# A change to a kernel

A Trainium2 kernel in Tile for eight cores. Each change is traced through the code before it is run; then its result is given, and at the end why.

## The inputs

From the reference program:

~~~python
D_MODEL = 2048
BATCH = 1
SEQ = 512
DEPTH = 1
N_META = 16
D_MIX = D_MODEL
ATTN_WIDTH = D_MIX // 2
MLSTM_WIDTH = D_MIX - ATTN_WIDTH
ATTN_HEAD_DIM = 64
ATTN_HEADS = ATTN_WIDTH // (2 * ATTN_HEAD_DIM)
ATTN_V_DIM = 2 * ATTN_HEAD_DIM
ROPE_THETA = 10000.0
Q_BLOCK = 128
PAD_LEN = Q_BLOCK - N_META
MLSTM_HEADS = 4
MLSTM_V_DIM = MLSTM_WIDTH // MLSTM_HEADS
MLSTM_QK_DIM = MLSTM_V_DIM // 2
MLSTM_CHUNK = 64
CONV_WIDTH = 4
FORGET_BIAS_INIT = 3.0
PEER_HEADS = 8
PEER_N_KEYS = 128
PEER_N_EXPERTS = PEER_N_KEYS * PEER_N_KEYS
PEER_SUB_DIM = 128
PEER_KEY_DIM = 2 * PEER_SUB_DIM
PEER_TOPK = 16
PEER_TOK_BLOCK = 128
EPS = 1e-6
NEG = -1e30
IN_SIZES = (
    ATTN_HEADS * 2 * ATTN_HEAD_DIM,
    ATTN_HEADS * 2 * ATTN_HEAD_DIM,
    ATTN_HEADS * ATTN_V_DIM,
    MLSTM_HEADS * MLSTM_QK_DIM,
    MLSTM_HEADS * MLSTM_QK_DIM,
    MLSTM_HEADS * MLSTM_V_DIM,
    MLSTM_HEADS * MLSTM_V_DIM,
    MLSTM_HEADS,
    MLSTM_HEADS,
)
IN_COLS = sum(IN_SIZES)
def setup_float32(seed: int = 0) -> dict:
    key = jax.random.key(0)
    ks = jax.random.split(key, 18)
    f32 = jnp.float32
    nrm = lambda k, shape, scale: scale * jax.random.normal(k, shape, f32)
    return {
        'x': nrm(ks[0], (BATCH, SEQ, D_MODEL), 1.0),
        'meta_tokens': nrm(ks[1], (N_META, D_MODEL), 1.0),
        'norm_mix_w': 1.0 + nrm(ks[2], (DEPTH, D_MODEL), 0.02),
        'w_in': nrm(ks[3], (DEPTH, D_MODEL, IN_COLS), D_MODEL ** -0.5),
        'attn_lambda_qk': nrm(ks[4], (DEPTH, 4, ATTN_HEAD_DIM), 0.1),
        'attn_subln_w': 1.0 + nrm(ks[5], (DEPTH, ATTN_V_DIM), 0.02),
        'mlstm_conv_w': nrm(ks[6], (DEPTH, CONV_WIDTH, 2 * MLSTM_HEADS * MLSTM_QK_DIM), CONV_WIDTH ** -0.5),
        'mlstm_conv_b': nrm(ks[7], (DEPTH, 2 * MLSTM_HEADS * MLSTM_QK_DIM), 0.02),
        'mlstm_i_b': nrm(ks[8], (DEPTH, MLSTM_HEADS), 0.1),
        'mlstm_f_b': FORGET_BIAS_INIT + nrm(ks[9], (DEPTH, MLSTM_HEADS), 0.5),
        'mlstm_norm_w': 1.0 + nrm(ks[10], (DEPTH, MLSTM_WIDTH), 0.02),
        'w_out': nrm(ks[11], (DEPTH, D_MIX, D_MODEL), D_MIX ** -0.5),
        'norm_ffn_w': 1.0 + nrm(ks[12], (DEPTH, D_MODEL), 0.02),
        'peer_w_q': nrm(ks[13], (DEPTH, D_MODEL, PEER_HEADS * PEER_KEY_DIM), D_MODEL ** -0.5),
        'peer_sub_keys': nrm(ks[14], (DEPTH, PEER_HEADS, 2, PEER_N_KEYS, PEER_SUB_DIM), PEER_SUB_DIM ** -0.5),
        'peer_u': nrm(ks[15], (DEPTH, PEER_N_EXPERTS, D_MODEL), D_MODEL ** -0.5),
        'peer_v': nrm(ks[16], (DEPTH, PEER_N_EXPERTS, D_MODEL), D_MODEL ** -0.5),
        'norm_final_w': 1.0 + nrm(ks[17], (D_MODEL,), 0.02),
    }
def setup_float32(seed=0):
    import zlib
    import numpy as np
    out = dict(_drawn_inputs(seed))
    spreads = {}
    factors = {'norm_mix_w': 2.743,
     'attn_lambda_qk': 8.0,
     'attn_subln_w': 5.126,
     'mlstm_conv_b': 8.0,
     'mlstm_i_b': 64.0,
     'mlstm_norm_w': 8.0,
     'norm_ffn_w': 8.0,
     'peer_w_q': 6.42,
     'peer_sub_keys': 6.43,
     'peer_u': 7.066,
     'peer_v': 6.408,
     'norm_final_w': 8.004}
    for name, (base, spread) in spreads.items():
        noise = np.random.default_rng([zlib.crc32(name.encode()), seed]).standard_normal(out[name].shape)
        drawn = base * np.exp(spread * noise) if base else spread * noise
        out[name] = __import__('jax').numpy.asarray(drawn.astype(out[name].dtype))
    for name, factor in factors.items():
        out[name] = (out[name] * factor).astype(out[name].dtype)
    return out
def setup_inputs():
    return {k: jnp.asarray(v).astype(jnp.bfloat16) for k, v in setup_float32(0).items()}
~~~

## The kernel

This version passes the check below. Parts that the changes do not touch are left out, as marked.

~~~python
import math
import ml_dtypes
import numpy as np
import concourse.bass as bass
import concourse.tile as tile
from concourse import mybir
from concourse.kernels.custom_comms.mesh import (
    tile_mesh_allgather_device,
    tile_mesh_alltoall_device,
    tile_mesh_reducescatter_device,
)
F = mybir.dt.float32
B = mybir.dt.bfloat16
H = mybir.dt.float16
U32 = mybir.dt.uint32
AF = mybir.ActivationFunctionType
ALU = mybir.AluOpType
AX = mybir.AxisListType
RG = [list(range(8))]
EPS = 1e-6
ALL = ("core_a", "core_b", "hbm")
def input_shard_spec():
    return {
        "peer_w_q": (None, None, ALL),
        "peer_sub_keys": (None, ALL, None, None, None),
        "peer_u": (None, ALL, None),
        "peer_v": (None, ALL, None),
        "mlstm_norm_w": (None, ALL),
        "mlstm_i_b": (None, ("core_a", "core_b")),
        "mlstm_f_b": (None, ("core_a", "core_b")),
    }
def _tables():
# ... lines 33 to 46 left out
    lut = np.tile(np.arange(16, dtype=np.float32)[None, :], (16, 1)).reshape(1, 256).repeat(128, 0)
# ... lines 48 to 50 left out
def kernel(tc, ins, outs, dbg=None):
    nc = tc.nc
    te, ve, se, ge, sy = nc.tensor, nc.vector, nc.scalar, nc.gpsimd, nc.sync
# ... lines 54 to 56 left out
    x1d = nc.dram_tensor("x1d", [64, 2048], H)
    pid = nc.partition_id()
    hd = pid // 2
    AO, BO, CO = 0, 65536, 131072
    NB = {"z": 3, "tp": 2, "at": 3}
    with (
        tc.tile_pool(name="big", bufs=1) as big,
        tc.tile_pool(name="ps", bufs=1, space=bass.MemoryType.PSUM) as psp,
    ):
        cnt = [0]
        def sb(name, shape, dt, off):
            cnt[0] += 1
            return big.tile(list(shape), dt, name=name, offset=off, tag=f"{name}_{cnt[0]}")
        def ps(kind, dt=F):
            n = 512 if dt == F else 1024
            cnt[0] += 1
            return psp.tile([128, n], dt, name=f"ps{cnt[0]}", tag=kind, bufs=NB[kind])
        alt = [0]
        def acc():
            alt[0] += 1
            return ps("z" if alt[0] % 2 else "at")
        cur = [0]
        def bump(name, shape, dt):
            n = int(np.prod(shape[1:])) * mybir.dt.size(dt)
            n = (n + 31) // 32 * 32
            t = sb(name, shape, dt, cur[0])
            cur[0] += n
            return t
        def rsqrt(dst, src, scale):
            se.activation(dst, src, AF.Sqrt, bias=epsT[0:dst.shape[0]], scale=scale)
            ve.reciprocal(dst, dst)
        C2 = CO + 12288
        TOP = 212800
        PERS = TOP - 4608
# ... lines 91 to 94 left out
        blk = bump("blk", [128, 128], F)
        onesF = bump("onesF", [128, 128], F)
        onesB = bump("onesB", [128, 128], B)
        vT = bump("vT", [128, 48], F)
        cmB = bump("cmB", [128, 128], B)
        lut = bump("lut", [128, 256], F)
# ... lines 101 to 104 left out
        def tiny(name, n, dt=F):
            return bump(name, [128, n], dt)
        winQ = sb("winQ", [128, 16, 256], B, AO)
        xlo = sb("xlo", [128, 16, 528], H, AO + 8192)
        winM = sb("winM", [128, 16, 256], B, AO + 25088)
        winG = sb("winG", [128, 16, 2], B, AO + 33280)
        xhi = sb("xhi", [128, 16, 528], H, AO + 33344)
        winN = sb("winN", [128, 16, 384], B, AO + 50240)
        diag = [sb(f"dg{i}", [128, 4, 128], H, AO + 62528 + 1024 * i) for i in range(2)]
        lamt = sb("lamt", [128, 256], B, AO + 64576)
        xnp = [sb(f"xn{p}", [128, 4, 512], B, BO + 4096 * p) for p in range(4)]
        xm = sb("xm", [16, 2048], B, BO + 16384)
        vecA = sb("vecA", [16, 128], B, BO + 20480)
        vec = sb("vec", [48, 128], B, BO + 20736)
        ftmp = sb("ftmp", [128, 128], F, BO + 21248)
        xmt = sb("xmt", [128, 16, 16], F, BO + 21760)
        cur[0] = C2
        rsbc = bump("rsbc", [128, 528], F)
        rcos = bump("rcos", [128, 528], F)
        rsin = bump("rsin", [128, 528], F)
        rotm = bump("rotm", [128, 128], F)
        zr = [bump(f"zr{i}", [128, 528], F) for i in range(2)]
        ra = bump("ra", [128, 528], F)
        cmT = bump("cmT", [128, 128], F)
        mpre = [bump(f"mpre{i}", [128, 532], H) for i in range(2)]
        qr = bump("qr", [128, 528], F)
        kr = bump("kr", [128, 528], F)
        Z2 = bump("Z2", [2, 528], F)
        rowS = bump("rowS", [1, 528], F)
        rowM = sb("rowM", [1, 528], F, C2 + 4224)
        rowI = sb("rowI", [1, 528], F, AO + 4096)
        rowC = sb("rowC", [1, 528], F, C2 + 2112)
        vmhi = bump("vmhi", [128, 5, 258], H)
        vmlo = bump("vmlo", [128, 5, 256], H)
        osig = bump("osig", [128, 4, 128], F)
        subw = bump("subw", [128, 128], F)
        subB = bump("subB", [128, 128], B)
        mnw = bump("mnw", [128, 128], B)
        m16 = [bump(f"m16{i}", [128, 528], H) for i in range(2)]
        Pt = [bump(f"P{i}", [128, 2, 528], H) for i in range(2)]
        At = [bump(f"A{i}", [128, 528], H) for i in range(4)]
        ATt = [bump(f"AT{i}", [128, 5, 128], H) for i in range(2)]
        Wt = [bump(f"W{i}", [128, 512], F) for i in range(2)]
        dgm = bump("dgm", [128, 4, 128], F)
        SW = bump("SW", [128, 5, 512], H)
        mix = bump("mix", [128, 4, 260], F)
        junk = bump("junk", [128, 512], B)
        gb = bump("gb", [1, 4], F)
        gbB = bump("gbB", [1, 4], B)
        ssqp = bump("ssqp", [128, 5, 4], F)
        rs5 = tiny("rs5", 8)
        nrs = tiny("nrs", 8)
        ccol = tiny("ccol", 8)
        emt = tiny("emt", 4)
        lam = tiny("lam", 4)
        ssa = tiny("ssa", 4)
        mxs = [[tiny(f"mx{t}{c}", 4) for c in range(2)] for t in range(4)]
        Zs = [tiny(f"Z{t}", 8) for t in range(4)]
# ... lines 163 to 171 left out
        for p in range(4):
            sy.dma_start(xnp[p][:], x3[:, :, p * 512:(p + 1) * 512])
            kk = slice(p * 4, p * 4 + 4)
            sy.dma_start(winQ[:, kk, 0:128], w2[:, kk, bass.ds(pid * 128, 128)])
            sy.dma_start(winQ[:, kk, 128:256], w2[:, kk, bass.ds(1024 + pid * 128, 128)])
# ... lines 177 to 203 left out
        pv = ps("tp", B)
# ... lines 205 to 219 left out
        def xtrans(k):
            p, kk = divmod(k, 4)
            px = ps("tp", B)
            for t in range(4):
                te.transpose(px[:, t * 128:t * 128 + 128], xnp[p][:, t, kk * 128:(kk + 1) * 128], identB[:])
            se.activation(xhi[:, k, 16:528], px[:, 0:512], AF.Copy, scale=vT[:, k:k + 1])
            ve.scalar_tensor_tensor(xlo[:, k, 16:528], px[:, 0:512], vT[:, k:k + 1], xhi[:, k, 16:528], ALU.mult, ALU.subtract)
            t = kk
            se.activation(junk[:], xnp[p][:, t], AF.Square, accum_out=ssqp[:, t, p:p + 1])
# ... lines 229 to 238 left out
        pv = ps("tp", B)
        te.transpose(pv[:, 0:26], vec[0:26, :], identB[0:26, 0:26])
        ve.tensor_copy(vT[:, 16:42], pv[:, 0:26])
        pxm = ps("tp", B)
# ... lines 243 to 266 left out
        pb, pb2 = ps("tp"), ps("tp")
# ... lines 268 to 276 left out
        prm = ps("tp")
# ... lines 278 to 300 left out
        def scores(t):
            nx = (t + 1) * 128
            P, Z = Pt[t % 2], Zs[t]
            segs = [(0, 16 + nx)] if t < 3 else [(0, 400), (400, 528)]
            banks = {}
            def raw(c):
                cs = slice(c * 64, c * 64 + 64)
                for si in reversed(range(len(segs))):
                    lo, hi = segs[si]
                    banks[c, si] = ps("at")
                    te.matmul(banks[c, si][:, 0:hi - lo], qr[cs, 16 + t * 128:144 + t * 128], kr[cs, lo:hi], start=True, stop=si != len(segs) - 1)
            def soft(c):
                mx = mxs[t][c]
                last = len(segs) - 1
                n = segs[last][1] - segs[last][0]
                te.matmul(banks[c, last][:, n - 128:n], identB[:], cmB[:], start=False, stop=True)
                for si, (lo, hi) in enumerate(segs):
                    ve.tensor_reduce(mx[:, si:si + 1], banks[c, si][:, 0:hi - lo], AX.X, ALU.max)
                if last:
                    ve.tensor_tensor(mx[:, 0:1], mx[:, 0:1], mx[:, 1:2], ALU.max)
                ve.tensor_scalar(mx[:, 2:3], mx[:, 0:1], -0.125, None, ALU.mult)
                for si, (lo, hi) in enumerate(segs):
                    se.activation(P[:, c, lo:hi], banks[c, si][:, 0:hi - lo], AF.Exp, bias=mx[:, 2:3], scale=0.125,
                                  accum_out=Z[:, 2 * c + si:2 * c + si + 1])
                if last:
                    ve.tensor_tensor(Z[:, 2 * c:2 * c + 1], Z[:, 2 * c:2 * c + 1], Z[:, 2 * c + 1:2 * c + 2], ALU.add)
            if t < 3:
                raw(0)
                raw(1)
                soft(0)
                soft(1)
            else:
                for c in range(2):
                    raw(c)
                    soft(c)
            rz, A_ = rzs[t], At[t]
            ve.reciprocal(rz[:], Z[:, 0:4:2])
            ve.tensor_tensor(rz[:, 1:2], rz[:, 1:2], neglam, ALU.mult)
            n = 144 + t * 128
            ve.tensor_scalar(P[:, 1, 0:n], P[:, 1, 0:n], rz[:, 1:2], None, ALU.mult)
            ve.scalar_tensor_tensor(A_[:, 0:n], P[:, 0, 0:n], rz[:, 0:1], P[:, 1, 0:n], ALU.mult, ALU.add)
        po = []
        def atrans(t):
            A_, AT = At[t], ATt[t % 2]
            pt = ps("tp", H)
            te.transpose(pt[:, 512:640], A_[:, 0:128], identH[:])
            for j in range(t + 1):
                te.transpose(pt[:, j * 128:(j + 1) * 128], A_[:, 16 + j * 128:144 + j * 128], identH[:])
            se.copy(AT[0:16, 4], pt[0:16, 512:640])
            se.copy(AT[:, 0:t + 1], pt[:, 0:t * 128 + 128].rearrange("p (j q) -> p j q", q=128))
        def pvmm(t):
            if not po:
                po.append(ps("z"))
            ts_ = slice(t * 128, (t + 1) * 128)
            AT = ATt[t % 2]
            for n_, j in enumerate([4] + list(range(t + 1))):
                te.matmul(po[0][:, ts_], AT[:, j], vmhi[:, j, 0:128], start=n_ == 0, stop=False)
                te.matmul(po[0][:, ts_], AT[:, j], vmlo[:, j, 0:128], start=False, stop=n_ == t + 1)
            se.activation(junk[:, 0:128], po[0][:, ts_], AF.Square, accum_out=ssa[:, t:t + 1])
        def ztile(off):
            a, b = ps("z"), ps("tp")
            for k in range(16):
                te.matmul(a[:], winM[:, k, off:off + 128], xhi[:, k, 16:528], start=k == 0, stop=k == 15)
            for k in range(16):
                te.matmul(b[:, 0:16], winM[:, k, off:off + 128], xhi[:, k, 0:16], start=k == 0, stop=k == 15)
            return a, b
        def conv(i):
            sgm = zr[i]
            a = ps("z")
            for j in range(4):
                te.matmul(a[:], diag[i][:, j], mpre[i][:, 16 + j:528 + j], start=j == 0, stop=j == 3)
            bias = vT[:, 40 + i:41 + i]
            if i:
                b = ps("tp")
                for j in range(4):
                    te.matmul(b[:, 0:16], diag[i][:, j], mpre[i][:, j:16 + j], start=j == 0, stop=j == 3)
                se.activation(sgm[:, 0:16], b[:, 0:16], AF.Sigmoid, bias=bias)
                ve.scalar_tensor_tensor(m16[i][:, 0:16], b[:, 0:16], bias, sgm[:, 0:16], ALU.add, ALU.mult)
            se.activation(sgm[:, 16:528], a[:], AF.Sigmoid, bias=bias)
            ve.scalar_tensor_tensor(m16[i][:, 16:528], a[:], bias, sgm[:, 16:528], ALU.add, ALU.mult)
        def mevac(i, a, b):
            mp = mpre[i]
            ve.tensor_tensor(mp[:, 19:531], a[:], rsbc[:, 16:528], ALU.mult)
            ve.tensor_tensor(mp[:, 3:19], b[:, 0:16], rsbc[:, 0:16], ALU.mult)
        def nmm(t):
            a = ps("z")
            w = slice(0, 128) if t == 4 else slice(16 + t * 128, 144 + t * 128)
            nn = 256 if t == 4 else 384
            for k in range(16):
                te.matmul(a[:, 0:nn], xhi[:, k, w], winN[:, k, 0:nn], start=k == 0, stop=k == 15)
            n = 16 if t == 4 else 128
            rr = rs5[0:n, t:t + 1]
            se.activation(vmhi[0:n, t, 0:256], a[0:n, 0:256], AF.Copy, scale=rr)
            ve.scalar_tensor_tensor(vmlo[0:n, t], a[0:n, 0:256], rr, vmhi[0:n, t, 0:256], ALU.mult, ALU.subtract)
            if t < 4:
                se.activation(osig[:, t], a[:, 256:384], AF.Exp, scale=nrs[:, t:t + 1])
                ve.tensor_scalar(osig[:, t], osig[:, t], 1.0, None, ALU.add)
                ve.reciprocal(osig[:, t], osig[:, t])
                ve.tensor_tensor(osig[:, t], osig[:, t], mnw[:], ALU.mult)
        def swtile(st):
            ns, c0 = (16, 0) if st == 4 else (128, st * 128)
            N = 512 - c0
            W = Wt[st % 2]
            bias = ccol[0:ns, st:st + 1]
            if st == 4:
                se.activation(W[0:16, :], Mb[0:16, :], AF.Exp, bias=bias)
            else:
                se.activation(W[:, 0:128], dgm[:, st], AF.Exp, bias=bias)
                if N > 128:
                    se.activation(W[:, 128:N], Mb[:, c0 + 128:512], AF.Exp, bias=bias)
            pq = ps("at")
            kcol = slice(0, 128) if st == 4 else slice(16 + c0, 144 + c0)
            te.matmul(pq[:, 0:N], m16[1][:, kcol], m16[0][:, 16 + c0:528], start=True, stop=True)
            ve.scalar_tensor_tensor(SW[0:ns, st, c0:512], pq[0:ns, 0:N], 128.0 ** -0.5, W[0:ns, 0:N], ALU.mult, ALU.mult)
        def numer(t):
            pn = ps("at")
            ts_ = slice(t * 128, (t + 1) * 128)
            for n_, s in enumerate([4] + list(range(t + 1))):
                te.matmul(pn[:, 0:129], SW[:, s, ts_], vmhi[:, s, 128:257], start=n_ == 0, stop=False)
                te.matmul(pn[:, 0:128], SW[:, s, ts_], vmlo[:, s, 128:256], start=False, stop=n_ == t + 1)
            den = dens[t]
            ve.tensor_scalar(den[:], pn[:, 128:129], -1.0, emt[:, t:t + 1], ALU.mult, ALU.max)
            ve.tensor_tensor(den[:], den[:], pn[:, 128:129], ALU.max)
            ve.reciprocal(den[:], den[:])
            se.activation(junk[:, 128:256], pn[:, 0:128], AF.Square, scale=den[:], accum_out=mix[:, t, 256:257])
            ve.scalar_tensor_tensor(mix[:, t, 128:256], pn[:, 0:128], den[:], osig[:, t], ALU.mult, ALU.mult)
        for i in range(2):
            for j in range(4):
                ve.tensor_scalar(diag[i][:, j], identF[:], vT[:, 32 + 4 * i + j:33 + 4 * i + j], None, ALU.mult)
        ve.tensor_scalar(nrs[:, 0:4], rs5[:, 0:4], -1.0, None, ALU.mult)
        ve.tensor_scalar(subw[:], subB[:], 0.8, None, ALU.mult)
        l4 = lamt[:].rearrange("p (a b d) -> p a b d", a=2, b=2)
        lprod = ftmp[:].rearrange("p (a d) -> p a d", a=2)
        ve.tensor_tensor(lprod, l4[:, :, 0], l4[:, :, 1], ALU.mult)
        ve.tensor_reduce(lam[:, 0:2], lprod, AX.X, ALU.add)
        se.activation(lam[:, 0:2], lam[:, 0:2], AF.Exp)
        ve.tensor_tensor(lam[:, 2:3], lam[:, 1:2], lam[:, 0:1], ALU.subtract)
        ve.tensor_scalar(neglam, lam[:, 2:3], -0.2, None, ALU.add)
        mqa = ztile(0)
        mevac(0, *mqa)
        mka = ztile(128)
        mevac(1, *mka)
        scores(0)
        ve.tensor_tensor_scan(rowM[:], onesF[0:1, 0:1].to_broadcast([1, 528]), rowS[:], 0.0, ALU.mult, ALU.add)
        ve.scalar_tensor_tensor(rowC[:], Z2[0:1, :], gb[:, 0:1], rowM[:], ALU.add, ALU.add)
        ve.tensor_tensor_scan(rowI[:], rowC[:], rowC[:], -3.0e38, ALU.max, ALU.max)
        ve.tensor_tensor(rowS[:], rowM[:], rowI[:], ALU.subtract)
        ve.tensor_scalar(rowM[:], rowI[:], -1.0, None, ALU.mult)
        nmm(4)
        scores(1)
        conv(0)
        conv(1)
        nmm(0)
        scores(2)
        pc = ps("tp")
        one1 = onesF[0:1, 0:1]
        for t in range(4):
            sl = slice(16 + t * 128, 144 + t * 128)
            te.matmul(pc[:, t:t + 1], rowC[:, sl], one1, start=True, stop=True)
            te.matmul(pc[:, 5 + t:6 + t], rowS[:, sl], one1, start=True, stop=True)
        te.matmul(pc[0:16, 4:5], rowC[:, 0:16], one1, start=True, stop=True)
        Mb = ps("z")
        te.matmul(Mb[:], onesF[0:1, :], rowM[:, 16:528], start=True, stop=True)
        ve.tensor_copy(ccol[:, 0:4], pc[:, 0:4])
        ve.tensor_copy(ccol[0:16, 4:5], pc[0:16, 4:5])
        ve.tensor_scalar(emt[:], pc[:, 5:9], 85.0, None, ALU.min)
        ve.tensor_tensor(dgm[:], Mb[:].rearrange("p (j t) -> p j t", j=4), cmT[:, None, :].to_broadcast([128, 4, 128]), ALU.add)
        se.activation(emt[:], emt[:], AF.Exp)
        for st in (4, 0, 1, 2, 3):
            swtile(st)
        nmm(1)
        scores(3)
        atrans(0)
        pvmm(0)
        numer(0)
        nmm(2)
        atrans(1)
        pvmm(1)
        numer(1)
        nmm(3)
        se.activation(lam[:, 0:1], osig[:, 3, 0:1], AF.Sqrt)
        atrans(2)
        pvmm(2)
        numer(2)
        atrans(3)
        pvmm(3)
        numer(3)
        rsqrt(ssa[:], ssa[:], 1.0 / 128)
        for t in range(4):
            ve.scalar_tensor_tensor(mix[:, t, 0:128], po[0][:, t * 128:(t + 1) * 128], ssa[:, t:t + 1], subw[:], ALU.mult, ALU.mult)
        wout = [sb(f"wout{k}", [128, 2048], B, BO + 4096 * k) for k in range(16)]
        wo = ins["w_out"][0].rearrange("(k p) c -> k p c", p=128)
        for k in list(range(7, 16)) + list(range(7)):
            sy.dma_start(wout[k][:], wo[k])
        uT = [sb(f"uT{e}", [128, 16, 128], B, AO + 4096 * e) for e in range(16)]
        u3 = ins["peer_u"][0].rearrange("(e p) d -> e p d", p=128)
        uss = {}
        def uload(e):
            off = AO + 36864 + 4096 * (e - 6) if 6 <= e < 13 else CO + 4096 * (e % 3)
            us = sb(f"us{e}", [128, 2048], B, off)
            sy.dma_start(us[:], u3[e])
            uss[e] = us
        rot = [0]
        def utrans(e, engs):
            us = uss.pop(e)
            for hf in range(2):
                rot[0] += 1
                pu = ps(("z", "at")[rot[0] % 2], B)
                for k in range(8):
                    kk = hf * 8 + k
                    te.transpose(pu[:, k * 128:(k + 1) * 128], us[:, kk * 128:(kk + 1) * 128], identB[:])
                dst = uT[e][:, hf * 8:hf * 8 + 8]
                src = pu[:].rearrange("p (k e) -> p k e", k=8)
                if engs[hf] == "a":
                    se.copy(dst, src)
                else:
                    ve.tensor_copy(dst, src)
            if e < 6:
                uload(e + 3 if e < 3 else e + 10)
        for e in range(3):
            uload(e)
        mixr = sb("mixr", [64, 8, 260], F, C2 + 4096)
        mixT = sb("mixT", [128, 16, 128], H, C2 + 12416)
        xpad = sb("xpad", [128, 2048], B, C2)
        x1T = sb("x1T", [128, 16, 64], F, C2 + 16512)
        t1 = sb("t1", [128, 16, 64], F, C2 + 20608)
        lob = [sb(f"lob{i}", [128, 4, 64], F, C2 + 24704 + 1024 * i) for i in range(2)]
        sq = sb("sq", [128, 16, 64], B, C2 + 26752)
        own = sb("own", [128, 16, 64], H, C2 + 28800)
        x1h = sb("x1h", [128, 16, 64], H, C2 + 30848)
        wq = sb("wq", [128, 16, 256], B, C2 + 32896)
# ... lines 532 to 536 left out
        rsm = sb("rsm", [64, 4], F, C2 + 64128)
        scr = sb("scr", [1, 16], H, C2 + 64416)
        rsv = sb("rsv", [128, 64], F, C2 + 64160)
        ve.memset(xpad[64:128], 0.0)
        xr = x2.rearrange("(a r j) d -> r a j d", r=8, j=16)
        for aa in range(4):
            sy.dma_start(xpad[aa * 16:(aa + 1) * 16], xr[bass.ds(pid, 1), aa].rearrange("r j d -> (r j) d"))
        sy.dma_start(wq[:], ins["peer_w_q"][0].rearrange("(k p) c -> p k c", p=128))
        sy.dma_start(keyN[:], ins["peer_sub_keys"][0, 0].rearrange("s n d -> n s d"))
        for e in range(6, 13):
            uload(e)
        tile_mesh_alltoall_device(tc, mixr[:], mix[:], "R (S j) a f -> S (a j) R f", replica_groups=RG)
        with tc.manual_schedule(engines={mybir.EngineType.PE}):
            for e in range(3):
                utrans(e, "av")
            pk = ps("tp", B)
            for s in range(2):
                te.transpose(pk[:, s * 128:(s + 1) * 128], keyN[:, s], identB[:])
            ve.tensor_copy(keyT[:], pk[:, 0:256].rearrange("p (s n) -> p s n", s=2))
            ve.tensor_tensor(rsm[:], mixr[:, 0::2, 256], mixr[:, 1::2, 256], ALU.add)
            rsqrt(rsm[:], rsm[:], 1.0 / 256)
            for h in range(4):
                ve.tensor_scalar(dgr[:, h], identF[0:64, 0:64], rsm[:, h:h + 1], None, ALU.mult)
            for hf in range(2):
                pm_ = ps("at")
                for r in range(8):
                    if hf == 0:
                        te.transpose(pm_[:, r * 64:(r + 1) * 64], mixr[:, r, 0:128], identF[0:64, 0:64])
                    else:
                        te.matmul(pm_[:, r * 64:(r + 1) * 64], mixr[:, r, 128:256], dgr[:, r // 2], start=True, stop=True)
                src = pm_[:].rearrange("p (k t) -> p k t", k=8)
                hi = mixT[:, hf * 8:hf * 8 + 8, 0:64]
                se.copy(hi, src)
                ve.tensor_tensor(mixT[:, hf * 8:hf * 8 + 8, 64:128], src, hi, ALU.subtract)
            pss = ps("tp")
            for g in range(4):
                pw = acc()
                gs = slice(g * 4, g * 4 + 4)
                for k0 in (0, 8):
                    for c4 in range(4):
                        c = g * 4 + c4
                        o = slice(c4 * 128, c4 * 128 + 128)
                        for k in range(k0, k0 + 8):
                            te.matmul(pw[:, o], wout[k][:, c * 128:(c + 1) * 128], mixT[:, k], start=k == 0 and c4 == 0, stop=False)
# ... lines 581 to 587 left out
                se.copy(lob[g % 2][:], pv4[:, :, 1])
                ve.tensor_tensor(x1T[:, gs], pv4[:, :, 0], lob[g % 2][:], ALU.add)
                se.activation(sq[:, gs], x1T[:, gs], AF.Square)
                ve.tensor_tensor(t1[:, gs], x1T[:, gs], vT[:, 16 + g * 4:20 + g * 4, None].to_broadcast([128, 4, 64]), ALU.mult)
                se.copy(x1h[:, gs], x1T[:, gs])
            for c in range(12, 16):
                te.matmul(pss[:, 0:64], onesB[:], sq[:, c], start=False, stop=c == 15)
            se.activation(rsv[:], pss[:, 0:64], AF.Sqrt, bias=epsT[:], scale=1.0 / 2048)
            ve.reciprocal(pss[:, 64:128], rsv[:])
            for i in range(2):
                hs = slice(i * 8, i * 8 + 8)
                ve.tensor_tensor(own[:, hs], t1[:, hs], pss[:, None, 64:128].to_broadcast([128, 8, 64]), ALU.mult)
            with tc.collective(replica_groups=RG, shared_outs=[h2[0][:], h2[1][:]], sems=2) as cc:
                for i in range(2):
                    cc.remote_dma_broadcast_einops(h2[i][:], own[:, i * 8:i * 8 + 8], remote_sem=cc.sems[i], repeat="R p k t -> S p R k t")
                for i in range(2):
                    cc.wait_inc(cc.sems[i], 16, acquire=[h2[i][:]])
            for e in range(3, 10):
                utrans(e, "av")
            for hf in range(2):
                pr = ps("tp", H)
                for k in range(8):
                    te.transpose(pr[0:64, k * 128:(k + 1) * 128], x1h[:, hf * 8 + k], identH[:])
                se.copy(x1n[:, hf * 1024:(hf + 1) * 1024], pr[0:64, :])
            for e in range(10, 16):
                utrans(e, "av")
        S0 = C2 + 36992
        S1 = C2 + 60544
        qT = sb("qT", [128, 2, 512], F, C2)
        ssb = sb("ssb", [128, 4, 2, 128], F, C2 + 4096)
        Aact = sb("Aact", [128, 16, 512], B, C2 + 8320)
        OH1 = [sb(f"OH1{i}", [128, 128, 16], H, C2 + 24704 + 4096 * i) for i in range(2)]
        iotC = sb("iotC", [128, 128, 16], H, CO)
        OH2 = [sb(f"OH2{i}", [128, 128, 16], H, CO + 4096 + 4096 * i) for i in range(2)]
        cand = sb("cand", [128, 2, 256], F, S0)
        lk = sb("lk", [128, 2, 16, 16], F, S0 + 2048)
# ... lines 624 to 627 left out
        i16f = bump("i16f", [128, 2, 2, 16], F)
        b16 = bump("b16", [128, 2, 16], F)
        g16 = sb("g16", [128, 2, 16], F, C2 + 8192)
        p16 = bump("p16", [128, 2, 2, 16], U32)
        p16f = bump("p16f", [128, 2, 2, 16], F)
        pck = bump("pck", [128, 2, 3, 16], F)
        zz = bump("zz", [128, 2], F)
        rt = bump("rt", [16, 8, 3, 2, 16], H)
        assert cur[0] <= PERS, cur[0] - PERS
        Gs = [sb(f"Gs{t}", [128, 8, 256], H, AO + 4096 * t) for t in range(4)]
        Gt = [sb(f"Gt{t}", [128, 128, 16], H, AO + 16384 + 4096 * t) for t in range(4)]
        sy.dma_start(x1d[:], x1n[:])
        sy.dma_start(iotC[:].rearrange("p a b -> p (a b)"), d_iot[0].partition_broadcast(128))
        vS = [sb(f"vS{e}", [128, 2048], B, BO + 4096 * e) for e in range(16)]
        v3 = ins["peer_v"][0].rearrange("(e p) d -> e p d", p=128)
        hold = sy.dma_start(scr[:], h2[1][0:1, 7, 7, 0:16])
        with tc.issue_after(hold.ins):
            for e in range(16):
                sy.dma_start(vS[e][:], v3[e])
        h2v = [h2[i][:].rearrange("p r k (a j) -> p k a r j", a=4) for i in range(2)]
        def h2k(k):
            return h2v[k // 8][:, k % 8]
# ... lines 650 to 656 left out
        def u_mm(e):
            pa = acc()
            for k in range(16):
                te.matmul(pa[:], uT[e][:, k], h2k(k), start=k == 0, stop=k == 15)
            se.activation(Aact[:, e], pa[:], AF.Gelu)
        for hf in range(2):
            pz = ps("tp")
            for tt in range(2):
                t = hf * 2 + tt
                for s in range(2):
                    te.matmul(pz[:, (tt * 2 + s) * 128:(tt * 2 + s + 1) * 128], qT[:, s, t * 128:(t + 1) * 128], keyT[:, s], start=True, stop=True)
            se.copy(ssb[:, hf * 2:hf * 2 + 2], pz[:].rearrange("p (t s n) -> p t s n", t=2, s=2))
        NEGB = -3.0e38
        l3 = lut[:].rearrange("p (k a) -> p k a", k=16)
        def topk(pr):
            for tt in range(2):
                t = pr * 2 + tt
                for s in range(2):
                    sv = ssb[:, t, s]
                    ve.max(v16[:, tt, s, 0:8], sv)
                    ve.max_index(i16[:, s, tt, 0:8], v16[:, tt, s, 0:8], sv)
                    ve.match_replace(wk[:], v16[:, tt, s, 0:8], sv, NEGB)
                    ve.max(v16[:, tt, s, 8:16], wk[:])
                    ve.max_index(i16[:, s, tt, 8:16], v16[:, tt, s, 8:16], wk[:])
                cd = cand[:, tt]
                ve.tensor_tensor(cd.rearrange("p (a b) -> p a b", a=16), v16[:, tt, 0, :, None].to_broadcast([128, 16, 16]),
                                 v16[:, tt, 1, None, :].to_broadcast([128, 16, 16]), ALU.add)
                ve.max(b16[:, tt, 0:8], cd)
# ... lines 685 to 703 left out
        def exchange(pr):
            for tt in range(2):
                pp = ps("tp")
                for c in range(3):
                    te.transpose(pp[0:16, c * 128:(c + 1) * 128], pck[:, tt, c], identF[:])
                se.copy(rt[:, :, :, tt].rearrange("k s c j -> k c s j"), pp[0:16, 0:384].rearrange("k (c s j) -> k c s j", c=3, s=8))
            tile_mesh_alltoall_device(tc, rta[pr][:].rearrange("p c a j -> p (c a j)"), rt[:].rearrange("k s c a j -> k s (c a j)"),
                                      "R k S f -> S (R k) f", replica_groups=RG)
        def gbuild(a):
            r_ = rta[a // 2]
            oh1, oh2 = OH1[a % 2], OH2[a % 2]
            ix = [r_[:, c, None, a % 2].to_broadcast([128, 128, 16]) for c in range(3)]
            ve.tensor_tensor(oh2[:], iotC[:], ix[1], ALU.is_equal)
            ve.tensor_tensor(oh1[:], iotC[:], ix[0], ALU.is_equal)
            ve.tensor_tensor(oh1[:], oh1[:], ix[2], ALU.mult)
            for c in range(4):
                pg = ps("tp")
                for j in range(4):
                    te.matmul(pg[:, j * 128:(j + 1) * 128], oh2[:, :, c * 4 + j], oh1[:, :, c * 4 + j], start=True, stop=True)
                se.copy(Gt[a][:, :, c * 4:c * 4 + 4], pg[:].rearrange("p (t i) -> p i t", i=128))
            tile_mesh_alltoall_device(tc, Gs[a][:], Gt[a][:].rearrange("p (s i) t -> p s (i t)", s=8), "R p S f -> S p R f", replica_groups=RG)
        def gmul(t, e0, e1):
            a = Aact[:, e0:e1, t * 128:(t + 1) * 128].rearrange("p e (r j) -> p e r j", j=16)
            g = Gs[t][:].rearrange("p r (i j) -> p i r j", j=16)
            ve.tensor_tensor(a, a, g[:, e0:e1], ALU.mult)
        topk(0)
# ... lines 730 to 741 left out
                exchange(1)
                gbuild(1)
            if e == 9:
                gbuild(2)
            if e == 10:
                gbuild(3)
            if e == 14:
                gmul(0, 0, 12)
        gmul(0, 12, 16)
        O0 = AO + 32768
        ysb = [sb(f"ysb{t}", [128, 2048], B, O0 + 4096 * t) for t in range(4)]
        fin = [sb(f"fin{t}", [128, 8, 256], B, O0 + 16384 + 4096 * t) for t in range(4)]
        O1 = AO + 16384
        rsx = [sb(f"rsx{t}", [128, 256], B, O1 + 512 * t) for t in range(4)]
        fo = [sb(f"fo{t}", [128, 256], F, O1 + 2048 + 1024 * t) for t in range(4)]
        fb = [sb(f"fb{t}", [128, 256], B, O1 + 6144 + 512 * t) for t in range(4)]
        x1r = sb("x1r", [128, 4, 256], H, O1 + 8192)
        wfin = sb("wfin", [128, 256], B, O1 + 10240)
        jk2 = sb("jk2", [128, 256], F, O1 + 10752)
        s12 = [sb(f"s12{t}", [128, 4], F, O1 + 11776 + 32 * t) for t in range(4)]
        sy.dma_start(x1r[:], x1d[:].rearrange("(a j) (g n) -> (j g) a n", a=4, g=8))
# ... lines 763 to 765 left out
        def final_a(t):
            ve.tensor_tensor(fo[t][:], rsx[t][:], x1r[:, t], ALU.add)
            s1, s2 = s12[t][:, 0:1], s12[t][:, 1:2]
            se.activation(jk2[:], fo[t][:], AF.Square, accum_out=s1)
        def final_b(t):
            s1, s2 = s12[t][:, 0:1], s12[t][:, 1:2]
            pf2 = ps("tp")
            te.matmul(pf2[:, 0:1], blk[:], s1, start=True, stop=True)
            rsqrt(s2, pf2[:, 0:1], 1.0 / 2048)
            ve.scalar_tensor_tensor(fb[t][:], fo[t][:], s2, wfin[:], ALU.mult, ALU.mult)
            tile_mesh_allgather_device(tc, fin[t][:], fb[t][:], "R p n -> S p R n", replica_groups=RG)
            sy.dma_start(og[t], fin[t][:])
        with tc.manual_schedule(engines={mybir.EngineType.PE, mybir.EngineType.Activation, mybir.EngineType.DVE}):
            se.activation(s12[0][:, 2:3], epsT[:], AF.Sqrt)
            for t in range(4):
                for n in range(4):
# ... lines 782 to 795 left out
~~~

## The check

Each version is built for the chip and then run in the instruction-level simulator with its race detector on. The run must end, and the outputs must be finite and agree with the reference within bounds. A version can fail by a data race, a semaphore race, a deadlock, NaN or inf, wrong values, a read of memory that it has not written, or a refusal by the build. The simulator fills memory that was never written with NaN and refuses most reads of bytes that still belong to an earlier tile. Tile gives a tile its slot at its first write; tiles of one tag take their slots in the order in which the code first writes them, while other ready work may be reordered; a deadlock over slots is found when the kernel is built.

## Change 1, to the kernel above

~~~diff
--- before.py
+++ after.py
@@ -130,6 +130,8 @@
         qr = bump("qr", [128, 528], F)
         kr = bump("kr", [128, 528], F)
         Z2 = bump("Z2", [2, 528], F)
+        rcy0 = sb("rcy0", [128, 528], F, BO + 22784)
+        rcy1 = ra
         rowS = bump("rowS", [1, 528], F)
         rowM = sb("rowM", [1, 528], F, C2 + 4224)
         rowI = sb("rowI", [1, 528], F, AO + 4096)
@@ -365,19 +367,21 @@
                 te.matmul(b[:, 0:16], winM[:, k, off:off + 128], xhi[:, k, 0:16], start=k == 0, stop=k == 15)
             return a, b
         def conv(i):
-            sgm = zr[i]
+            th, y = zr[i], (rcy0, rcy1)[i]
             a = ps("z")
             for j in range(4):
                 te.matmul(a[:], diag[i][:, j], mpre[i][:, 16 + j:528 + j], start=j == 0, stop=j == 3)
-            bias = vT[:, 40 + i:41 + i]
+            n0 = 16
             if i:
+                n0 = 0
                 b = ps("tp")
                 for j in range(4):
                     te.matmul(b[:, 0:16], diag[i][:, j], mpre[i][:, j:16 + j], start=j == 0, stop=j == 3)
-                se.activation(sgm[:, 0:16], b[:, 0:16], AF.Sigmoid, bias=bias)
-                ve.scalar_tensor_tensor(m16[i][:, 0:16], b[:, 0:16], bias, sgm[:, 0:16], ALU.add, ALU.mult)
-            se.activation(sgm[:, 16:528], a[:], AF.Sigmoid, bias=bias)
-            ve.scalar_tensor_tensor(m16[i][:, 16:528], a[:], bias, sgm[:, 16:528], ALU.add, ALU.mult)
+                se.activation(th[:, 0:16], b[:, 0:16], AF.Tanh, scale=0.5, bias=nrs[:, 5:6])
+                se.activation(y[:, 0:16], b[:, 0:16], AF.Identity, bias=vT[:, 41:42])
+            se.activation(th[:, 16:528], a[:], AF.Tanh, scale=0.5, bias=nrs[:, 4 + i:5 + i])
+            se.activation(y[:, 16:528], a[:], AF.Identity, bias=vT[:, 40 + i:41 + i])
+            ve.scalar_tensor_tensor(m16[i][:, n0:528], th[:, n0:528], 1.0, y[:, n0:528], ALU.add, ALU.mult)
         def mevac(i, a, b):
             mp = mpre[i]
             ve.tensor_tensor(mp[:, 19:531], a[:], rsbc[:, 16:528], ALU.mult)
@@ -393,10 +397,8 @@
             se.activation(vmhi[0:n, t, 0:256], a[0:n, 0:256], AF.Copy, scale=rr)
             ve.scalar_tensor_tensor(vmlo[0:n, t], a[0:n, 0:256], rr, vmhi[0:n, t, 0:256], ALU.mult, ALU.subtract)
             if t < 4:
-                se.activation(osig[:, t], a[:, 256:384], AF.Exp, scale=nrs[:, t:t + 1])
-                ve.tensor_scalar(osig[:, t], osig[:, t], 1.0, None, ALU.add)
-                ve.reciprocal(osig[:, t], osig[:, t])
-                ve.tensor_tensor(osig[:, t], osig[:, t], mnw[:], ALU.mult)
+                se.activation(osig[:, t], a[:, 256:384], AF.Tanh, scale=nrs[:, t:t + 1])
+                ve.scalar_tensor_tensor(osig[:, t], osig[:, t], 1.0, mnw[:], ALU.add, ALU.mult)
         def swtile(st):
             ns, c0 = (16, 0) if st == 4 else (128, st * 128)
             N = 512 - c0
@@ -411,7 +413,7 @@
             pq = ps("at")
             kcol = slice(0, 128) if st == 4 else slice(16 + c0, 144 + c0)
             te.matmul(pq[:, 0:N], m16[1][:, kcol], m16[0][:, 16 + c0:528], start=True, stop=True)
-            ve.scalar_tensor_tensor(SW[0:ns, st, c0:512], pq[0:ns, 0:N], 128.0 ** -0.5, W[0:ns, 0:N], ALU.mult, ALU.mult)
+            ve.scalar_tensor_tensor(SW[0:ns, st, c0:512], pq[0:ns, 0:N], 0.25 * 128.0 ** -0.5, W[0:ns, 0:N], ALU.mult, ALU.mult)
         def numer(t):
             pn = ps("at")
             ts_ = slice(t * 128, (t + 1) * 128)
@@ -427,7 +429,9 @@
         for i in range(2):
             for j in range(4):
                 ve.tensor_scalar(diag[i][:, j], identF[:], vT[:, 32 + 4 * i + j:33 + 4 * i + j], None, ALU.mult)
-        ve.tensor_scalar(nrs[:, 0:4], rs5[:, 0:4], -1.0, None, ALU.mult)
+        ve.tensor_scalar(nrs[:, 0:4], rs5[:, 0:4], 0.5, None, ALU.mult)
+        ve.tensor_scalar(mnw[:], mnw[:], 0.5, None, ALU.mult)
+        ve.tensor_scalar(nrs[:, 4:6], vT[:, 40:42], 0.5, None, ALU.mult)
         ve.tensor_scalar(subw[:], subB[:], 0.8, None, ALU.mult)
         l4 = lamt[:].rearrange("p (a b d) -> p a b d", a=2, b=2)
         lprod = ftmp[:].rearrange("p (a d) -> p a d", a=2)
@@ -436,68 +440,18 @@
         se.activation(lam[:, 0:2], lam[:, 0:2], AF.Exp)
         ve.tensor_tensor(lam[:, 2:3], lam[:, 1:2], lam[:, 0:1], ALU.subtract)
         ve.tensor_scalar(neglam, lam[:, 2:3], -0.2, None, ALU.add)
-        mqa = ztile(0)
-        mevac(0, *mqa)
-        mka = ztile(128)
-        mevac(1, *mka)
-        scores(0)
-        ve.tensor_tensor_scan(rowM[:], onesF[0:1, 0:1].to_broadcast([1, 528]), rowS[:], 0.0, ALU.mult, ALU.add)
-        ve.scalar_tensor_tensor(rowC[:], Z2[0:1, :], gb[:, 0:1], rowM[:], ALU.add, ALU.add)
-        ve.tensor_tensor_scan(rowI[:], rowC[:], rowC[:], -3.0e38, ALU.max, ALU.max)
-        ve.tensor_tensor(rowS[:], rowM[:], rowI[:], ALU.subtract)
-        ve.tensor_scalar(rowM[:], rowI[:], -1.0, None, ALU.mult)
-        nmm(4)
-        scores(1)
-        conv(0)
-        conv(1)
-        nmm(0)
-        scores(2)
-        pc = ps("tp")
-        one1 = onesF[0:1, 0:1]
-        for t in range(4):
-            sl = slice(16 + t * 128, 144 + t * 128)
-            te.matmul(pc[:, t:t + 1], rowC[:, sl], one1, start=True, stop=True)
-            te.matmul(pc[:, 5 + t:6 + t], rowS[:, sl], one1, start=True, stop=True)
-        te.matmul(pc[0:16, 4:5], rowC[:, 0:16], one1, start=True, stop=True)
-        Mb = ps("z")
-        te.matmul(Mb[:], onesF[0:1, :], rowM[:, 16:528], start=True, stop=True)
-        ve.tensor_copy(ccol[:, 0:4], pc[:, 0:4])
-        ve.tensor_copy(ccol[0:16, 4:5], pc[0:16, 4:5])
-        ve.tensor_scalar(emt[:], pc[:, 5:9], 85.0, None, ALU.min)
-        ve.tensor_tensor(dgm[:], Mb[:].rearrange("p (j t) -> p j t", j=4), cmT[:, None, :].to_broadcast([128, 4, 128]), ALU.add)
-        se.activation(emt[:], emt[:], AF.Exp)
-        for st in (4, 0, 1, 2, 3):
-            swtile(st)
-        nmm(1)
-        scores(3)
-        atrans(0)
-        pvmm(0)
-        numer(0)
-        nmm(2)
-        atrans(1)
-        pvmm(1)
-        numer(1)
-        nmm(3)
-        se.activation(lam[:, 0:1], osig[:, 3, 0:1], AF.Sqrt)
-        atrans(2)
-        pvmm(2)
-        numer(2)
-        atrans(3)
-        pvmm(3)
-        numer(3)
-        rsqrt(ssa[:], ssa[:], 1.0 / 128)
-        for t in range(4):
-            ve.scalar_tensor_tensor(mix[:, t, 0:128], po[0][:, t * 128:(t + 1) * 128], ssa[:, t:t + 1], subw[:], ALU.mult, ALU.mult)
         wout = [sb(f"wout{k}", [128, 2048], B, BO + 4096 * k) for k in range(16)]
         wo = ins["w_out"][0].rearrange("(k p) c -> k p c", p=128)
         for k in list(range(7, 16)) + list(range(7)):
             sy.dma_start(wout[k][:], wo[k])
-        uT = [sb(f"uT{e}", [128, 16, 128], B, AO + 4096 * e) for e in range(16)]
+        uslot = [4, 5, 6, 7, 8, 9, 10, 11, 12, 13, 14, 15, 0, 1, 2, 3]
+        uT = [sb(f"uT{e}", [128, 16, 128], B, AO + 4096 * uslot[e]) for e in range(16)]
+        stage = [CO, CO + 4096, CO + 8192, AO, AO + 4096, AO + 8192, AO + 12288, CO, CO + 4096, CO + 8192,
+                 AO + 61440, AO, AO + 4096, AO + 8192, AO + 12288, CO]
         u3 = ins["peer_u"][0].rearrange("(e p) d -> e p d", p=128)
         uss = {}
         def uload(e):
-            off = AO + 36864 + 4096 * (e - 6) if 6 <= e < 13 else CO + 4096 * (e % 3)
-            us = sb(f"us{e}", [128, 2048], B, off)
+            us = sb(f"us{e}", [128, 2048], B, stage[e])
             sy.dma_start(us[:], u3[e])
             uss[e] = us
         rot = [0]
@@ -515,10 +469,68 @@
                     se.copy(dst, src)
                 else:
                     ve.tensor_copy(dst, src)
-            if e < 6:
-                uload(e + 3 if e < 3 else e + 10)
-        for e in range(3):
+            for n_ in {0: [7], 1: [8], 2: [9], 3: [10, 11], 4: [12], 5: [13], 6: [14], 7: [15]}.get(e, []):
+                uload(n_)
+        for e in range(7):
             uload(e)
+        with tc.manual_schedule(engines={mybir.EngineType.PE}):
+            mqa = ztile(0)
+            mevac(0, *mqa)
+            ve.tensor_tensor_scan(rowM[:], onesF[0:1, 0:1].to_broadcast([1, 528]), rowS[:], 0.0, ALU.mult, ALU.add)
+            ve.scalar_tensor_tensor(rowC[:], Z2[0:1, :], gb[:, 0:1], rowM[:], ALU.add, ALU.add)
+            ve.tensor_tensor_scan(rowI[:], rowC[:], rowC[:], -3.0e38, ALU.max, ALU.max)
+            ve.tensor_tensor(rowS[:], rowM[:], rowI[:], ALU.subtract)
+            ve.tensor_scalar(rowM[:], rowI[:], -1.0, None, ALU.mult)
+            mka = ztile(128)
+            mevac(1, *mka)
+            scores(0)
+            nmm(4)
+            scores(1)
+            conv(0)
+            conv(1)
+            nmm(0)
+            scores(2)
+            pc = ps("tp")
+            one1 = onesF[0:1, 0:1]
+            for t in range(4):
+                sl = slice(16 + t * 128, 144 + t * 128)
+                te.matmul(pc[:, t:t + 1], rowC[:, sl], one1, start=True, stop=True)
+                te.matmul(pc[:, 5 + t:6 + t], rowS[:, sl], one1, start=True, stop=True)
+            te.matmul(pc[0:16, 4:5], rowC[:, 0:16], one1, start=True, stop=True)
+            Mb = ps("z")
+            te.matmul(Mb[:], onesF[0:1, :], rowM[:, 16:528], start=True, stop=True)
+            ve.tensor_copy(ccol[:, 0:4], pc[:, 0:4])
+            ve.tensor_copy(ccol[0:16, 4:5], pc[0:16, 4:5])
+            ve.tensor_scalar(emt[:], pc[:, 5:9], 85.0, None, ALU.min)
+            ve.tensor_tensor(dgm[:], Mb[:].rearrange("p (j t) -> p j t", j=4), cmT[:, None, :].to_broadcast([128, 4, 128]), ALU.add)
+            se.activation(emt[:], emt[:], AF.Exp)
+            nmm(1)
+            swtile(4)
+            swtile(0)
+            atrans(0)
+            scores(3)
+            nmm(2)
+            swtile(1)
+            swtile(2)
+            pvmm(0)
+            numer(0)
+            atrans(1)
+            swtile(3)
+            nmm(3)
+            se.activation(lam[:, 0:1], osig[:, 3, 0:1], AF.Sqrt)
+            pvmm(1)
+            numer(1)
+            atrans(2)
+            utrans(0, "va")
+            pvmm(2)
+            numer(2)
+            atrans(3)
+            utrans(1, "va")
+            pvmm(3)
+            numer(3)
+        rsqrt(ssa[:], ssa[:], 1.0 / 128)
+        for t in range(4):
+            ve.scalar_tensor_tensor(mix[:, t, 0:128], po[0][:, t * 128:(t + 1) * 128], ssa[:, t:t + 1], subw[:], ALU.mult, ALU.mult)
         mixr = sb("mixr", [64, 8, 260], F, C2 + 4096)
         mixT = sb("mixT", [128, 16, 128], H, C2 + 12416)
         xpad = sb("xpad", [128, 2048], B, C2)
@@ -543,11 +555,9 @@
             sy.dma_start(xpad[aa * 16:(aa + 1) * 16], xr[bass.ds(pid, 1), aa].rearrange("r j d -> (r j) d"))
         sy.dma_start(wq[:], ins["peer_w_q"][0].rearrange("(k p) c -> p k c", p=128))
         sy.dma_start(keyN[:], ins["peer_sub_keys"][0, 0].rearrange("s n d -> n s d"))
-        for e in range(6, 13):
-            uload(e)
         tile_mesh_alltoall_device(tc, mixr[:], mix[:], "R (S j) a f -> S (a j) R f", replica_groups=RG)
         with tc.manual_schedule(engines={mybir.EngineType.PE}):
-            for e in range(3):
+            for e in range(2, 6):
                 utrans(e, "av")
             pk = ps("tp", B)
             for s in range(2):
@@ -602,14 +612,14 @@
                     cc.remote_dma_broadcast_einops(h2[i][:], own[:, i * 8:i * 8 + 8], remote_sem=cc.sems[i], repeat="R p k t -> S p R k t")
                 for i in range(2):
                     cc.wait_inc(cc.sems[i], 16, acquire=[h2[i][:]])
-            for e in range(3, 10):
+            for e in range(6, 11):
                 utrans(e, "av")
             for hf in range(2):
                 pr = ps("tp", H)
                 for k in range(8):
                     te.transpose(pr[0:64, k * 128:(k + 1) * 128], x1h[:, hf * 8 + k], identH[:])
                 se.copy(x1n[:, hf * 1024:(hf + 1) * 1024], pr[0:64, :])
-            for e in range(10, 16):
+            for e in range(11, 16):
                 utrans(e, "av")
         S0 = C2 + 36992
         S1 = C2 + 60544
@@ -634,7 +644,7 @@
         zz = bump("zz", [128, 2], F)
         rt = bump("rt", [16, 8, 3, 2, 16], H)
         assert cur[0] <= PERS, cur[0] - PERS
-        Gs = [sb(f"Gs{t}", [128, 8, 256], H, AO + 4096 * t) for t in range(4)]
+        Gs = [sb(f"Gs{t}", [128, 8, 256], H, AO + 32768 + 4096 * t) for t in range(4)]
         Gt = [sb(f"Gt{t}", [128, 128, 16], H, AO + 16384 + 4096 * t) for t in range(4)]
         sy.dma_start(x1d[:], x1n[:])
         sy.dma_start(iotC[:].rearrange("p a b -> p (a b)"), d_iot[0].partition_broadcast(128))
@@ -748,9 +758,9 @@
             if e == 14:
                 gmul(0, 0, 12)
         gmul(0, 12, 16)
-        O0 = AO + 32768
+        O0 = AO + 32768 + 16384
         ysb = [sb(f"ysb{t}", [128, 2048], B, O0 + 4096 * t) for t in range(4)]
-        fin = [sb(f"fin{t}", [128, 8, 256], B, O0 + 16384 + 4096 * t) for t in range(4)]
+        fin = [sb(f"fin{t}", [128, 8, 256], B, AO + 4096 * t) for t in range(4)]
         O1 = AO + 16384
         rsx = [sb(f"rsx{t}", [128, 256], B, O1 + 512 * t) for t in range(4)]
         fo = [sb(f"fo{t}", [128, 256], F, O1 + 2048 + 1024 * t) for t in range(4)]
~~~

### Trace

1. The hunks in order.
 - `rcy0` is a new tile at `BO + 22784`; `rcy1` aliases `ra`.
 - `conv` uses Tanh and Identity into `zr[i]` and `rcy0/rcy1`, then one vector op into `m16`.
 - `nmm` uses Tanh for `osig`.
 - `swtile` takes a factor 0.25.
 - `nrs[:, 0:4]` becomes 0.5·`rs5`, `mnw` is halved in place, and `nrs[:, 4:6]` is filled.
 - The `wout` loads and seven `uload` calls now come before the attention and mLSTM block, which sits in a PE manual schedule.
 - `uT` slots rotate through `uslot`, and `us` tiles take offsets from `stage`.
 - `utrans(0)` and `utrans(1)` move into the block; later `utrans` ranges and the upload chain change.
 - `Gs`, `ysb` and `fin` move within the AO region.

2. Arithmetic of `conv`. With y = a + bias, silu is y·0.5·(1 + tanh(y/2)). The Tanh takes scale 0.5 and bias `nrs[:, 4 + i]` = 0.5·`vT[:, 40 + i]`, so its argument is y/2. `m16` holds twice the old value on both sides, and `0.25 * 128.0 ** -0.5` removes the factor four. For i = 0 columns 0:16 are skipped; `swtile` reads `m16[0]` from column 16 upward. For i = 1, `n0 = 0` and both pieces of `th` and `y` are written. The values agree.

3. Arithmetic of `osig`. The old result was `mnw`/(1 + exp(-rs·a)). The new one is (tanh(0.5·rs·a) + 1)·0.5·`mnw`, the same function. `nrs` has eight columns, so 4:6 fits, and both bias columns are written before `conv`. The vector op reads two SBUF tensors starting at partition 0. Legal and equal.

4. PSUM in the block. `z` has three buffers. `Mb` lives until `swtile(3)`, `po[0]` from `pvmm(0)` to the final `mix`, which leaves one for `nmm(2)`. `swtile(3)` is issued before `nmm(3)`, so `Mb` can go. `utrans(0)` takes `rot` = 1, tag `at`, then `rot` = 2, tag `z`; each is evacuated by ScalarE or VectorE. `scores(3)` takes two `at` banks for c = 0, then two for c = 1, the second of which waits for an Exp of c = 0 already enabled by the mask matmul. No cycle arises here.

5. Later `stage` reuse. us7 takes CO after `utrans(0)`, us8 CO+4096 after `utrans(1)`, us9 CO+8192 after `utrans(2)`. us10 takes AO+61440 to 65536 after `utrans(3)`; `diag` and `lamt` there are finished. us11 reuses us3's place, us12 us4's, us13 us5's, us14 us6's, us15 us7's, each freed by the `utrans` that issues the load. uT12 to uT15 occupy AO to AO+16384, exactly the us11 to us14 places: `utrans(12)` writes uT12 at AO after us11 was read by `utrans(11)`; the following ones run the same way. This rotation closes.

6. The moved G and output tiles. `Gs` is at AO+32768 to 49152, `ysb` at AO+49152 to 65536, `fin` at AO to 16384, `Gt` at AO+16384 to 32768. They are disjoint from each other where alive together, and `rsx` and its neighbours still replace dead `Gt` bytes.

7. Who holds the bytes of the newly hoisted loads? `for e in range(7): uload(e)` now precedes the block. us3 is AO to AO+4096, us4 AO+4096 to 8192, us5 AO+8192 to 12288, us6 AO+12288 to 16384. `winQ` covers AO to 8192 and `xlo` AO+8192 to 25088; their final readers lie in lines left out, before this point. One more tile lies there: `rowI = sb("rowI", [1, 528], F, AO + 4096)`, 2112 bytes, AO+4096 to 6208. The diff leaves it in place.

8. Can `rowI` and us4 coexist? `rowI` is first written by `ve.tensor_tensor_scan(rowI[:], rowC[:], rowC[:], ...)`, now inside the block and after `uload(4)` in code order. us4 is released only after `utrans(4)`, called from `for e in range(2, 6)` after the all-to-all of `mix`. If us4 takes the bytes first, the scan waits for `utrans(4)`. PE runs the manual order in the block: `pc` matmuls on `rowC` and `rowS`, `Mb` on `rowM`, then the rest; `utrans(4)` stands in the later manual schedule, and its `z` and `at` tiles are first written after this block's. `rowS` and the final `rowM` are made from `rowI`, so PE cannot get past the `pc` and `Mb` matmuls. That closes a cycle: `rowI` waits for `utrans(4)`, which waits behind work needing `rowI`.

9. Could `rowI` win the bytes instead? Slots go at first write, and the two have different tags, so code order is not binding. The scan needs `rowC`, which lies at C2+2112 on `rcos`, and `rowM` at C2+4224 on `rsin`. Those tables are needed by the rotation of q and k, which follows the `winQ` projections. us4 needs only the release of `winQ`, stands earlier in code, and has an idle-capable issuing queue. us4 is therefore expected first. Left-out accessors of `winQ` could alter this, but nothing printed suggests it.

10. The same question for `rcy0`: BO+22784 plus 2112 bytes ends at BO+24896. `xmt` ends at BO+22784, so there is no overlap below. wout5 covers BO+20480 to 24576 and wout6 BO+24576 to 28672; both overlap. Their DMAs now stand in code before `conv(0)`, the first writer of `rcy0`. No printed earlier tile lies in wout6's range, so its load can take the bytes at once; wout5 waits for `vecA`, `vec`, `ftmp` and `xmt`, which are early. `wout[6]` is last read by the output projection after the all-to-all of `mix`. `mix` needs `SW`, which needs `m16[0]` from `rcy0`. So `conv(0)` waits for a release that needs `conv(0)`.

11. Does any order rescue step 10? `rcy0` would need its write scheduled before the wout6 load, yet that write follows `ztile(0)`, `mevac` and two `scores` calls on the manual PE order. The load has no printed predecessor and earlier priority. No line holds the load back; the `hold` and `issue_after` pair covers only `vS`.

12. Ranking. Numerics, PSUM and later staging close. Two slot cycles remain: `rcy0` against wout6 (and wout5), the firmer one, and `rowI` against us4. Both come from loads hoisted above first writes of tiles under them, and a slot cycle is found when the kernel is built, before any value or race can appear. The forecast is a deadlock over slots, uncertain only in the scheduler's choice of first writer.

Verdict before the run: it deadlocks (chance of passing: 17 in 100).

### Result

The version deadlocked.

~~~text
concourse.bass_interp.DeadlockException: Deadlock detected!
Tile mixr_1199 (needed by I-1228, InstRemoteDMABroadcastHostgenTriggerAnt from custom_comms/mesh.py::135) is waiting for a slot of tag 'mixr_214' of pool 'big' (bufs=1); live tiles on the bytes of that tag's free slots: rowC_154, rowM_152, zr0_141.
Tile xpad_1201 (needed by I-1219, InstMemset from kernel.py::552) is waiting for a slot of tag 'xpad_216' of pool 'big' (bufs=1); live tiles on the bytes of that tag's free slots: rowC_154.
Tile rcy0_150 (needed by I-851, InstActivation from kernel.py::383) is waiting for a slot of tag 'rcy0_44' of pool 'big' (bufs=1); live tiles on the bytes of that tag's free slots: wout5_658, wout6_659.
Tile rowI_153 (needed by I-755, InstTensorScalarPtr from kernel.py::481) is waiting for a slot of tag 'rowI_47' of pool 'big' (bufs=1); live tiles on the bytes of that tag's free slots: us4_709.
Tile us7_1110 (needed by I-1111, InstDMACopy from kernel.py::455) is waiting for a slot of tag 'us7_207' of pool 'big' (bufs=1); live tiles on the bytes of that tag's free slots: us0_701.
Tile us8_1163 (needed by I-1164, InstDMACopy from kernel.py::455) is waiting for a slot of tag 'us8_212' of pool 'big' (bufs=1); live tiles on the bytes of that tag's free slots: us1_703.
Tile us9_1255 (needed by I-1256, InstDMACopy from kernel.py::455) is waiting for a slot of tag 'us9_236' of pool 'big' (bufs=1); live tiles on the bytes of that tag's free slots: us2_705.
Tile us10_1277 (needed by I-1278, InstDMACopy from kernel.py::455) is waiting for a slot of tag 'us10_239' of pool 'big' (bufs=1); live tiles on the bytes of that tag's free slots: winN_124.
Tile us11_1279 (needed by I-1280, InstDMACopy from kernel.py::455) is waiting for a slot of tag 'us11_240' of pool 'big' (bufs=1); live tiles on the bytes of that tag's free slots: us3_707.
[cut]
~~~

## Trying a fix

Steps 8 and 10 found both cycles. The message's `rcy0_150`, needed at line 383, waits for `wout5_658` and `wout6_659`; `rowI_153`, needed at line 481, waits for `us4_709`. Each needs bytes free until `conv` and the scans finish; `winM`'s, released by `ztile(128)`, are.

~~~diff
--- before.py
+++ after.py
@@ -131,9 +131,9 @@
         kr = bump("kr", [128, 528], F)
         Z2 = bump("Z2", [2, 528], F)
-        rcy0 = sb("rcy0", [128, 528], F, BO + 22784)
+        rcy0 = sb("rcy0", [128, 528], F, AO + 25088)
         rcy1 = ra
         rowS = bump("rowS", [1, 528], F)
         rowM = sb("rowM", [1, 528], F, C2 + 4224)
-        rowI = sb("rowI", [1, 528], F, AO + 4096)
+        rowI = sb("rowI", [1, 528], F, AO + 27200)
         rowC = sb("rowC", [1, 528], F, C2 + 2112)
         vmhi = bump("vmhi", [128, 5, 258], H)
~~~

The tiles take AO+25088 to 27200 and 27200 to 29312, inside `winM`, above uT1's end at AO+24576. `rowI` now waits for `ztile(128)`, which needs nothing from it. `uT2` and `uT3`, first written after the block, wait only for finished row and `conv` work. PSUM rotation and later staging close when recounted. The remaining risk is a fault the deadlock hid, or a conflict in left-out lines. Chance of passing: 83 in 100.

The patched version passed the check.

The run confirms that both cycles are gone; the patched version was not run on a chip. The patch cures the fault for the check. It gives up an overlap: the `rowI` scan must now wait for `ztile(128)`. Issuing `uload(4)` after the rows would free `rowI` too, at the price of that early load. The forecast's "wait only for finished row and `conv` work" omits `winM` and, for `uT2`, `xlo`'s tail.

## Why change 1 failed

The rule: of tiles placed by offset that overlap, Tile keeps the first writes in program order, each waiting for the last use of the tiles written earlier on its bytes. A load hoisted above such a write must therefore be released without it. Before the change, the next printed tile on `rowI`'s bytes after `winQ` was uT1, written by a later `utrans`; `rcy0` did not exist, and the wout loads stood after the block.

On a chip. The build stops while the instructions are being ordered, so no program exists and nothing reaches a chip.

The trace in hindsight. Steps 8 and 10 decided it.

Step 9 says "code order is not binding", which is false: for overlapping tiles placed by offset the first writes keep program order. That removes the doubt of steps 9, 11 and 12 over who takes the bytes first; both cycles were certain.

Step 4 is false twice, without effect. "`Mb` lives until `swtile(3)`": for st = 3, N = 128, so only `dgm` is read, and the last reader is `swtile(2)`. "which leaves one for `nmm(2)`": `nmm(2)` stands before `pvmm(0)`, so `po[0]` is not yet taken there and two `z` banks remain.

Step 5 lists `diag` and `lamt` for us10's bytes but omits `winN`, which reaches AO+62528; its last reader is `nmm(3)`, before `utrans(3)` issues the load.

Step 7 leaves the last readers of `winQ` and `xlo` to left-out lines, and step 9 does so for `winQ`.

To carry over. When loads at fixed offsets are hoisted above a block, list every tile first written inside that block whose bytes they cover, and check whether the load's release needs that block to finish.
